# A change to a kernel

A Trainium2 kernel in Tile. Each change is traced through the code before it is run; then its result is given, and at the end why.

## The inputs

From the reference program:

~~~python
D_MODEL = 1024
BATCH = 1
SEQ = 4096
DEPTH = 1
D_MIX = D_MODEL
ATT_HEADS = 8
ATT_HEAD_DIM = 64
ATT_WIDTH = ATT_HEADS * ATT_HEAD_DIM
KV_LATENT = 128
IDX_HEADS = 8
IDX_DIM = 32
TOPK_MAX = 256
Q_BLOCK = 128
SSM_WIDTH = D_MIX - ATT_WIDTH
GROUP_CH = 16
N_GROUPS = SSM_WIDTH // GROUP_CH
STATE = 64
DT_MIN = 0.001
DT_MAX = 0.1
LN_EPS = 1e-5
RMS_EPS = 1e-6
DEEPNORM_ALPHA = (2 * DEPTH) ** 0.25
DEEPNORM_BETA = (8 * DEPTH) ** -0.25
SPLITS = (ATT_WIDTH, KV_LATENT, IDX_HEADS * IDX_DIM, IDX_DIM, IDX_HEADS, ATT_WIDTH, SSM_WIDTH, SSM_WIDTH)
D_IN = sum(SPLITS)
kernel_name = 'hymba_dsa_s5_deepnorm_trunk'
_drawn_inputs = setup_inputs
def setup_inputs(seed: int = 0) -> dict:
    key = jax.random.key(seed)
    ks = jax.random.split(key, 19)
    f = jnp.float32
    L = DEPTH
    nrm = jax.random.normal
    x = nrm(ks[0], (BATCH, SEQ, D_MODEL), f)
    w_in = nrm(ks[1], (L, D_MODEL, D_IN), f) * (D_MODEL ** -0.5)
    kv_norm_g = 1.0 + 0.1 * nrm(ks[2], (L, KV_LATENT), f)
    w_uk = nrm(ks[3], (L, ATT_HEADS, KV_LATENT, ATT_HEAD_DIM), f) * (KV_LATENT ** -0.5)
    w_uv = nrm(ks[4], (L, ATT_HEADS, KV_LATENT, ATT_HEAD_DIM), f) * (KV_LATENT ** -0.5) * DEEPNORM_BETA
    log_dt = jax.random.uniform(ks[5], (L, N_GROUPS), f, minval=math.log(DT_MIN), maxval=math.log(DT_MAX))
    n = jnp.arange(STATE, dtype=f)
    a_re = -0.5 + 0.01 * nrm(ks[6], (L, N_GROUPS, STATE), f)
    a_im = jnp.pi * n + 0.01 * nrm(ks[7], (L, N_GROUPS, STATE), f)
    b_re = nrm(ks[8], (L, N_GROUPS, STATE, GROUP_CH), f) * ((2 * GROUP_CH) ** -0.5)
    b_im = nrm(ks[9], (L, N_GROUPS, STATE, GROUP_CH), f) * ((2 * GROUP_CH) ** -0.5)
    c_re = nrm(ks[10], (L, N_GROUPS, GROUP_CH, STATE), f) * ((2 * STATE) ** -0.5)
    c_im = nrm(ks[11], (L, N_GROUPS, GROUP_CH, STATE), f) * ((2 * STATE) ** -0.5)
    d_skip = nrm(ks[12], (L, N_GROUPS, GROUP_CH), f)
    w_glu = nrm(ks[13], (L, SSM_WIDTH, 2 * SSM_WIDTH), f) * (SSM_WIDTH ** -0.5)
    b_glu = 0.01 * nrm(ks[14], (L, 2 * SSM_WIDTH), f)
    w_out = nrm(ks[15], (L, D_MIX, D_MODEL), f) * (D_MIX ** -0.5) * DEEPNORM_BETA
    ln_g = 1.0 + 0.1 * nrm(ks[16], (L, D_MODEL), f)
    ln_b = 0.01 * nrm(ks[17], (L, D_MODEL), f)
    return {'x': x, 'w_in': w_in, 'kv_norm_g': kv_norm_g, 'w_uk': w_uk, 'w_uv': w_uv,
            'log_dt': log_dt, 'a_re': a_re, 'a_im': a_im, 'b_re': b_re, 'b_im': b_im,
            'c_re': c_re, 'c_im': c_im, 'd_skip': d_skip, 'w_glu': w_glu, 'b_glu': b_glu,
            'w_out': w_out, 'ln_g': ln_g, 'ln_b': ln_b}
def setup_inputs(seed=0):
    import zlib
    import numpy as np
    out = dict(_drawn_inputs(seed))
    spreads = {}
    factors = {'kv_norm_g': 8.0,
     'w_uk': 3.473,
     'w_uv': 2.896,
     'log_dt': 64.0,
     'a_re': 64.0,
     'a_im': 64.0,
     'b_re': 64.0,
     'b_im': 64.0,
     'c_re': 64.0,
     'c_im': 64.0,
     'b_glu': 64.0,
     'ln_b': 5.794}
    for name, (base, spread) in spreads.items():
        noise = np.random.default_rng([zlib.crc32(name.encode()), seed]).standard_normal(out[name].shape)
        drawn = base * np.exp(spread * noise) if base else spread * noise
        out[name] = __import__('jax').numpy.asarray(drawn.astype(out[name].dtype))
    for name, factor in factors.items():
        out[name] = (out[name] * factor).astype(out[name].dtype)
    return out
~~~

## The kernel

This version passes the check below. Parts that the changes do not touch are left out, as marked.

~~~python
import math
from contextlib import ExitStack
import concourse.bass as bass
import concourse.tile as tile
from concourse import mybir
from concourse._compat import with_exitstack
from concourse.masks import make_identity
import concourse._compat as _compat
def _quiet(name, *args, **kwargs):
    pass
_compat.warn_once_per_call_stack = _quiet
_compat.log.warn_once_per_call_stack = _quiet
bass.log.warn_once_per_call_stack = _quiet
FT = mybir.dt.float32
FR = mybir.dt.float32r
BF = mybir.dt.bfloat16
I32 = mybir.dt.int32
AF = mybir.ActivationFunctionType
OP = mybir.AluOpType
AX = mybir.AxisListType
PSUM = bass.MemoryType.PSUM
DRAM = bass.MemoryType.DRAM
P = 128
S = 4096
D = 1024
KD = D // P
NT = S // P
C = 512
NCH = S // C
HEADS = 8
HD = 64
NSEL = 256
G = 32
GC = 16
ST = 64
L = 8
NK = S // L
BIG = 2.0 ** 100
OUTSIDE = -2.0 ** 90
SPARE = -2.0 ** 95
# ... lines 41 to 43 left out
AIM = NSEL - 4.5
# ... lines 45 to 47 left out
OFF_Q, OFF_CKV, OFF_QI, OFF_KW, OFF_GA, OFF_U, OFF_GS = 0, 512, 640, 896, 936, 1448, 1960
# ... lines 49 to 53 left out
def ft(ap):
    return ap.bitcast(FT)
# ... lines 56 to 61 left out
):
    nc = tc.nc
    PE, DVE, ACT, POOL, SP = nc.tensor, nc.vector, nc.scalar, nc.gpsimd, nc.sync
    consts = ctx.enter_context(tc.tile_pool(name="consts", bufs=1))
    dram = ctx.enter_context(tc.tile_pool(name="dram", bufs=1, space=DRAM))
    def split(hi, lo, src, scale=1.0):
        ACT.activation(hi, src, AF.Copy, scale=scale)
        if scale == 1.0:
            DVE.tensor_tensor(lo, src, ft(hi), op=OP.subtract)
        else:
            DVE.scalar_tensor_tensor(lo, src, scale, ft(hi), op0=OP.mult, op1=OP.subtract)
    def mm3(ps, lh, ll, rh, rl, first, last):
        PE.matmul(ps, lh, rh, start=first, stop=False)
        PE.matmul(ps, lh, rl, start=False, stop=False)
        PE.matmul(ps, ll, rh, start=False, stop=last)
    ident = consts.tile([P, P], FT, name="ident")
    make_identity(nc, ident)
    ones = consts.tile([P, P], FT, name="ones")
# ... lines 80 to 82 left out
    POOL.affine_select(out=capm, in_=capm, pattern=[[-1, P]], compare_op=OP.is_ge, fill=OUTSIDE, base=0,
                       channel_multiplier=1)
    kvg = consts.tile([P, 1], FT, name="kvg")
    SP.dma_start(kvg, kv_g[0].rearrange("(p o) -> p o", o=1))
    epsr = consts.tile([P, 1], FT, name="epsr")
    DVE.memset(epsr, RMS_EPS)
    bigc = consts.tile([P, 1], FT, name="bigc")
    DVE.memset(bigc, BIG)
    epsl = consts.tile([P, 1], FT, name="epsl")
    DVE.memset(epsl, LN_EPS)
    qT_d = dram.tile([512, S], FT, name="qT_d")
    ga_d = dram.tile([512, S], FT, name="ga_d")
    gs_d = dram.tile([512, S], FT, name="gs_d")
    u_d = dram.tile([512, L, NK], FT, name="u_d")
# ... lines 97 to 103 stand in the diff
    k_d = dram.tile([HEADS, P, S], FT, name="k_d")
    o_d = dram.tile([HEADS, P, S], FT, name="o_d")
    w_v = w_in[0].rearrange("(k p) e -> p k e", p=P)
# ... lines 107 to 124 stand in the diff
    spare = one.tile([P, 8], FT, name="spare")
    DVE.memset(spare, SPARE)
    neg1 = one.tile([P, 1], FT, name="neg1")
    DVE.memset(neg1, -1.0)
    half1 = one.tile([P, 1], FT, name="half1")
    DVE.memset(half1, 0.5)
    zc = one.tile([P, NT], FT, name="zc")
    gc = one.tile([P, NT], FT, name="gc")
    ic = one.tile([P, NT], FT, name="ic")
    fl = one.tile([P, NT], FT, name="fl")
    sdl = one.tile([P, NT], FT, name="sdl")
    DVE.memset(fl, 0.0)
    DVE.memset(sdl, 1.0)
    with ExitStack() as ph:
# ... lines 139 to 142 left out
        POOL.iota(n_, pattern=[[P, NT]], base=1, channel_multiplier=1, allow_small_or_imprecise_dtypes=True)
        DVE.tensor_scalar(n_, n_, float(NSEL + 1), None, op0=OP.max)
        DVE.reciprocal(p_, n_)
        DVE.tensor_scalar(p_, p_, AIM, None, op0=OP.mult)
        DVE.tensor_scalar(q_, p_, -1.0, 1.0, op0=OP.mult, op1=OP.add)
        DVE.tensor_tensor(q_, p_, q_, op=OP.min)
        ACT.activation(t_, q_, AF.Ln)
        ACT.activation(t_, t_, AF.Sqrt, scale=-2.0)
        DVE.tensor_scalar(q_, t_, 0.04481, 0.99229, op0=OP.mult, op1=OP.add)
        DVE.tensor_tensor(q_, q_, t_, op=OP.mult)
        DVE.tensor_scalar(q_, q_, 1.0, None, op0=OP.add)
        DVE.reciprocal(q_, q_)
        DVE.tensor_scalar(a_, t_, 0.27061, 2.30753, op0=OP.mult, op1=OP.add)
        DVE.tensor_tensor(a_, a_, q_, op=OP.mult)
        DVE.tensor_tensor(zc, t_, a_, op=OP.subtract)
        DVE.tensor_scalar(m_, p_, 0.5, -2.0, op0=OP.is_gt, op1=OP.mult)
        DVE.tensor_scalar(m_, m_, 1.0, None, op0=OP.add)
        DVE.tensor_tensor(zc, zc, m_, op=OP.mult)
        DVE.tensor_tensor(a_, zc, zc, op=OP.mult)
        ACT.activation(a_, a_, AF.Exp, scale=-0.5)
        DVE.scalar_tensor_tensor(ic, a_, 1.0 / math.sqrt(2 * math.pi), n_, op0=OP.mult, op1=OP.mult)
        DVE.reciprocal(gc, ic)
    def score(i, dst, tie):
        W = P * (i + 1)
        a = i % 2
        qst = wk.tile([P, HEADS, P], FR, name="qst")
        POOL.dma_start(qst, qs_d[i // 2, :, :, a * P:(a + 1) * P])
        for s0 in range(0, W, 1024):
            n = min(1024, W - s0)
            for h in range(HEADS):
                r = wk.tile([P, 1024], FT, name="relu", bufs=4)
                for q0 in range(0, n, C):
                    m = min(C, n - q0)
                    nn = (m + 255) // 256 * 256
                    pi = psi.tile([P, C], FT, name="ps_i")
                    PE.matmul(pi[:, :nn], qst[:, h, :], kst[:, s0 + q0:s0 + q0 + nn], start=True, stop=True)
                    ACT.activation(r[:, q0:q0 + m], pi[:, :m], AF.Relu)
                o = dst[:, s0:s0 + n]
# ... lines 181 to 188 stand in the diff
        SP.dma_start(mask_d[i * P:(i + 1) * P, :W], m[:, :W])
    def causal_only(i):
        W = P * (i + 1)
        m = wk.tile([P, S + 16], BF, name="m", bufs=1)
        if W > P:
            DVE.memset(m[:, :W - P], 0.0)
        DVE.tensor_scalar(m[:, W - P:W], capm, 0.0, BIG, op0=OP.is_lt, op1=OP.mult)
        store_mask(i, m)
    def buffers(group):
        per = 2 if P * (group[-1] + 1) <= S // 2 else 1
        out = []
        for k, i in enumerate(group):
            if k % per == 0:
                b = wk.tile([P, S + 16], FT, name="acc", bufs=4)
# ... lines 203 to 283 stand in the diff
        for i, v in zip(group, xs):
            score(i, v, False)
        def count(dst, thr, op):
            for k, i in enumerate(group):
                W = P * (i + 1)
                junk = wk.tile([P, S], mybir.dt.uint8, name="junk_d", bufs=1)
                t = thr if isinstance(thr, float) else thr[:, k:k + 1]
                DVE.tensor_scalar(junk[:, :W], xs[k][:, :W], t, None, op0=op, op1=OP.add,
                                  accum_out=dst[:, k:k + 1])
        cnt = wk.tile([P, 4], FT, name="s_1")[:, :n]
        ints = wk.tile([P, 5, 4], I32, name="ints")
        key, flip, cand, fb, upd = (ints[:, r, :n] for r in range(5))
        DVE.memset(key, 0)
        count(cnt, 0.0, OP.is_ge)
        DVE.tensor_scalar(flip, cnt, NSEL - 0.5, -1.0, op0=OP.is_lt, op1=OP.mult)
        for b in range(30, -1, -1):
            DVE.tensor_scalar(cand, key, 1 << b, None, op0=OP.bitwise_or)
            DVE.tensor_tensor(fb, cand, flip, op=OP.bitwise_xor)
            count(cnt, ft(fb), OP.is_ge)
            DVE.tensor_scalar(upd, cnt, NSEL - 0.5, None, op0=OP.is_ge)
            DVE.copy_predicated(key, upd, cand)
        DVE.tensor_tensor(fb, key, flip, op=OP.bitwise_xor)
        thr = ft(fb)
        count(cnt, thr, OP.is_gt)
        DVE.tensor_scalar(cnt, cnt, -1.0, float(NSEL), op0=OP.mult, op1=OP.add)
        for k, i in enumerate(group):
            W = P * (i + 1)
            v = xs[k][:, :W]
            eq = wk.tile([P, S], mybir.dt.uint8, name="junk_d", bufs=1)[:, :W]
            m = wk.tile([P, S + 16], BF, name="m", bufs=1)
            cum = m.bitcast(mybir.dt.int16)[:, :W]
            DVE.tensor_scalar(eq, v, thr[:, k:k + 1], None, op0=OP.is_equal)
            DVE.tensor_tensor_scan(cum, eq, eq, 0.0, op0=OP.add, op1=OP.max)
            DVE.scalar_tensor_tensor(eq, cum, cnt[:, k:k + 1], eq, op0=OP.is_le, op1=OP.mult)
            DVE.scalar_tensor_tensor(m[:, :W], v, thr[:, k:k + 1], eq, op0=OP.is_gt, op1=OP.add)
            DVE.tensor_scalar(m[:, :W], m[:, :W], 0.5, BIG, op0=OP.is_lt, op1=OP.mult)
            store_mask(i, m)
    with ExitStack() as ph:
        xp = ph.enter_context(tc.tile_pool(name="p_x", bufs=1))
        wp = ph.enter_context(tc.tile_pool(name="p_w", bufs=2))
        sm = ph.enter_context(tc.tile_pool(name="p_s", bufs=1))
        pst = ph.enter_context(tc.tile_pool(name="p_t", bufs=4, space=PSUM))
        selh = sm.tile([P, 4, P], FR, name="selh")
        sell = sm.tile([P, 4, P], FR, name="sell")
        kselh = sm.tile([P, P], FR, name="kselh")
        ksell = sm.tile([P, P], FR, name="ksell")
        for t in (selh, sell, kselh, ksell):
            DVE.memset(ft(t), 0.0)
        for h in range(4):
            for r in range(4):
                dst = selh if r < 2 else sell
                DVE.tensor_copy(dst[:, h, 32 * r:32 * r + 32], ident[:, 32 * h:32 * h + 32])
# ... lines 336 to 389 stand in the diff
                            split(st[:, :, 0:HD], st[:, :, HD:P], ps[:, hs])
                            SP.dma_start(v_d[hs, :, 4 * c + a, :].rearrange("h p v -> p h v"), ft(st))
# ... lines 392 to 398 stand in the diff
                    split(qh, ql, ps, 32 ** -0.5)
                    for h in range(4):
                        p2 = pst.tile([P, C], FT, name="ps_x")
                        PE.matmul(p2, selh[:, h, :], qh, start=True, stop=False)
                        PE.matmul(p2, sell[:, h, :], ql, start=False, stop=True)
                        st = sm.tile([P, C], FT, name="st", bufs=3)
                        ACT.activation(st, p2, AF.Copy)
                        SP.dma_start(qs_d[2 * c:2 * c + 2, :, 4 * j + h, :].rearrange("a p t -> p a t"),
                                     st.rearrange("p (a t) -> p a t", a=2))
                elif n == "kw":
                    kwf = sm.tile([P, C], FT, name="st", bufs=3)
                    DVE.tensor_copy(kwf, ps)
                    kh = sm.tile([P, C], FR, name="qh")
                    kl = sm.tile([P, C], FR, name="ql")
                    split(kh, kl, ps)
                    p2 = pst.tile([P, C], FT, name="ps_x")
                    PE.matmul(p2, kselh, kh, start=True, stop=False)
                    PE.matmul(p2, ksell, kl, start=False, stop=True)
                    ACT.activation(kst[:, cs], p2, AF.Copy)
                    p2 = pst.tile([P, C], FT, name="ps_x")
                    for a in range(4):
                        PE.transpose(p2[:, a * P:(a + 1) * P], kwf[:, a * P:(a + 1) * P], ident)
                    ACT.activation(wi[:, 4 * c:4 * c + 4, :], p2.rearrange("p (a b) -> p a b", a=4)[:, :, 32:40],
                                   AF.Copy, scale=HEADS ** -0.5)
                elif n == "ckv":
                    craw = sm.tile([P, C], FT, name="st", bufs=3)
                    ACT.activation(craw, ps, AF.Copy)
# ... lines 426 to 435 stand in the diff
                    rows = slice(j * P, (j + 1) * P)
                    if n == "u":
                        ACT.activation(st.rearrange("p (t k) -> p t k", t=L),
                                       ps.rearrange("p (k t) -> p t k", t=L), AF.Copy)
                        SP.dma_start(u_d[rows, :, c * C // L:(c + 1) * C // L],
                                     st.rearrange("p (t k) -> p t k", t=L))
                        continue
                    if n == "q":
                        ACT.activation(st, ps, AF.Copy, scale=-HD ** -0.5)
                    else:
                        ACT.activation(st, ps, AF.Silu)
                    dst = {"q": qT_d, "ga": ga_d, "gs": gs_d}[n]
                    SP.dma_start(dst[rows, cs], st)
        def parameters():
            room = [wk.tile([P, S + 16], FT, name="acc", bufs=4) for _ in range(2)]
            at = [0, 0]
            def new(*shape, dtype=FT, parts=P):
                n = math.prod(shape)
                r = 0 if at[0] + n <= S else 1
                v = room[r][:parts, at[r]:at[r] + n]
                at[r] += n
                assert at[r] <= S
                if dtype != FT:
                    v = v.bitcast(dtype)
                if len(shape) == 2:
                    v = v.rearrange("p (a b) -> p a b", a=shape[0])
                if len(shape) == 3:
                    v = v.rearrange("p (a b c) -> p a b c", a=shape[0], b=shape[1])
                return v
# ... lines 465 to 475 left out
                ps = pst.tile([P, C], FT, name="ps_x")
# ... lines 477 to 519 left out
            p1, p2, p3 = 6.28125, 1.9340515136718750e-3, 1.2556659146019e-06
# ... lines 521 to 590 left out
            DVE.tensor_tensor(t6, Br, bc(fi), op=OP.mult)
            DVE.tensor_tensor(col("BBs"), col("BBs"), t6, op=OP.subtract)
            cnat = new(2, 2, ST)
            for j in range(4):
                g8 = slice(8 * j, 8 * j + 8)
                for dst, src in ((cnat[:, 0, 0], c_re), (cnat[:, 0, 1], c_im), (cnat[:, 1, 0], c_im),
                                 (cnat[:, 1, 1], c_re)):
                    SP.dma_start(dst, src[0, g8].rearrange("g c p -> (g c) p"))
                for v, dst in enumerate((col("Cn"), col("Cs"))):
                    ps = pst.tile([P, C], FT, name="ps_x")
                    PE.transpose(ps[:, :P], cnat[:, v].rearrange("p a b -> p (a b)"), ident)
                    o, i_ = dst[:, g8], ps[:, :P].rearrange("p (g c) -> p g c", g=8)
                    if v == 0:
                        DVE.tensor_scalar(o, i_, nsgn, None, op0=OP.mult)
# ... lines 605 to 649 stand in the diff
    DVE.tensor_copy(jm[:, 0:64], ident[:, 64:128])
    DVE.tensor_copy(jm[:, 64:128], ident[:, 0:64])
    class Batch:
        def __init__(self, b):
            self.b = b
            self.pk = mt.tile([P, GH, NPK], FT, name="pk")
            SP.dma_start(self.pk, pk_d[b * GH:(b + 1) * GH].rearrange("g p k -> p g k"))
            self.U = mt.tile([P, GH, NK], FT, name="U")
            SP.dma_start(self.U, self.rows(u_d))
            self.M1 = s5o.tile([P, GH, GC, L], FT, name="M1")
            self.CA = s5o.tile([P, GH, GC, L + 1], FT, name="CA")
            self.RM = mt.tile([P, GH, P], FT, name="RM")
            self.Tz = mt.tile([P, GH, P], FT, name="Tz")
            self.X = mt.tile([P, GH, NK + 1], FT, name="X")
            POOL.memset(self.X[:, :, 0:1], 0.0)
            tt = POOL.tensor_tensor
            for dst, u, pu, v, pv, n, op in ((self.M1, "BB", "PRr", "BBs", "PIr", L, OP.add),
                                             (self.CA, "Cn", "PR", "Cs", "PI", L + 1, OP.subtract)):
                shape = [P, GH, GC, n]
# ... lines 669 to 678 left out
            shape = [P, GH, P]
# ... lines 680 to 699 left out
        def kernels(self):
# ... lines 701 to 714 left out
            shape = [P, GH, P]
            POOL.tensor_tensor(t9, ident[:, None, :].to_broadcast(shape), self.col("D").to_broadcast(shape),
                               op=OP.mult)
# ... lines 718 to 729 left out
        def blocks(self):
# ... lines 731 to 736 left out
            for k, first in rounds:
                d = 1 << k
                n = (P - first) // (2 * d) + 1
                new, old = (slice(f, f + (n - 1) * 2 * d + 1, 2 * d) for f in (first, first - d))
                shape = [P, 2, GH, n]
# ... lines 742 to 770 left out
    def all_steps():
        batches = [Batch(0), Batch(1)]
        before = None
        for b in range(NB):
# ... lines 775 to 779 left out
            if before:
                for step in before:
                    yield step
                    for _ in range(S5_GAPS[1]):
                        yield None
                if b + 1 < NB:
                    batches.append(Batch(b + 1))
                for _ in range(S5_GAPS[2]):
                    yield None
            before = second
        for _ in range(S5_GAPS[2]):
            yield None
        for step in before:
            yield step
# ... lines 794 to 800 stand in the diff
    with ExitStack() as ph:
        kp = ph.enter_context(tc.tile_pool(name="a_h", bufs=5))
        qp = ph.enter_context(tc.tile_pool(name="a_q", bufs=2))
        wk = ph.enter_context(tc.tile_pool(name="a_k", bufs=2))
        ps_s = ph.enter_context(tc.tile_pool(name="a_s", bufs=3, space=PSUM))
        ps_t = ph.enter_context(tc.tile_pool(name="a_t", bufs=3, space=PSUM))
        ps_o = ph.enter_context(tc.tile_pool(name="a_o", bufs=1, space=PSUM))
        KT, V, Q = {}, {}, {}
        def load_kv(h, k):
            KT[h, k] = kp.tile([P, 1024], FR, name="KT")
            POOL.dma_start(KT[h, k], k_d[h, :, k * 1024:(k + 1) * 1024])
            V[h, k] = kp.tile([P, 8, P], FR, name="V")
            POOL.dma_start(V[h, k], v_d[h, :, 8 * k:8 * k + 8, :])
# ... lines 814 to 822 left out
        class Pair:
# ... lines 824 to 830 left out
            def start(self, a, k):
                W, i, s0 = self.W[a], 2 * self.j + a, k * C
# ... lines 833 to 842 left out
            def score(self, a, k):
                h, j, W = self.h, self.j, self.W[a]
                if k * C % PW == 0:
                    self.start(a, k)
                mx = self.mx[:, a]
                QH, QL = Q[h, j // 4]
                qs = slice((j % 4) * 256 + a * P, (j % 4) * 256 + (a + 1) * P)
                s0 = k * C
                n = min(C, W - s0)
                nn = (n + 255) // 256 * 256
                ps = ps_s.tile([P, C], FT, name="ps_s")
                kk = KT[h, s0 // 1024][:, s0 % 1024:s0 % 1024 + nn]
                PE.matmul(ps[:, :nn], QH[:, qs], kk, start=True, stop=False)
                PE.matmul(ps[:, :nn], QL[:, qs], kk, start=False, stop=True)
                o = slice(s0 % PW, s0 % PW + n)
                DVE.tensor_tensor_reduce(self.sc[a][-1][:, o], ps[:, :n], self.mb[a][:, o], 1.0, TOP, OP.add, OP.min,
                                         mx[:, k:k + 1])
                nch = self.nch[a]
                if k == nch - 1:
                    nm = mx[:, 0:1]
                    if nch > 1:
                        nm = mx[:, 8:9]
                        DVE.tensor_reduce(nm, mx[:, :nch], axis=AX.X, op=OP.min)
                    self.exps[a] = [(nm, r, e0) for r, e0 in enumerate(range(0, W, PW))]
# ... lines 867 to 884 left out
                pl_ = wk.tile([P, 2, 256], FR, name="pl", bufs=4)
# ... lines 886 to 907 left out
        waiting = []
# ... lines 909 to 911 left out
        def exp_next(force=False):
            if waiting and (force or waiting[0][0] <= done):
                _, p, a = waiting.pop(0)
                p.exp(a)
        def score_next():
# ... lines 917 to 928 left out
            if k == p.nch[a] - 1:
                waiting.extend((done + HOLD, p, a) for _ in p.exps[a])
        def glu_weights():
# ... lines 932 to 934 left out
            wgp = ctx.enter_context(tc.tile_pool(name="g_w", bufs=1, side="right", reuse_waits="tile"))
            wgh = wgp.tile([P, 4, D], FR, name="wgh")
            wgl = wgp.tile([P, 4, D], FR, name="wgl")
            with tc.tile_pool(name="g_s", bufs=1, side="right", reuse_waits="tile") as st:
# ... lines 939 to 947 left out
        for n, p in enumerate(pairs):
            following = ends[min(n + 2, len(pairs))] - ends[n + 1]
            values += [(p, b, ends[n + 1] + LEAD + following * b // p.nb) for b in range(0, p.nb, 2)]
        with tc.manual_schedule(engines={PE_E, DVE_E, ACT_E}):
            for n in range(-AHEAD, len(values)):
                if n + AHEAD < len(values):
                    p, b, want = values[n + AHEAD]
                    more = False
# ... lines 956 to 978 left out
    with ExitStack() as ph:
        H = C // 2
        NH = S // H
        pool = lambda name, bufs: ph.enter_context(tc.tile_pool(name=name, bufs=bufs, reuse_waits="tile"))
        wk, wp, ld = pool("o_k", 2), pool("o_w", 1), pool("o_l", 1)
# ... lines 984 to 990 left out
        M = {}
# ... lines 992 to 1003 left out
            gs = wk.tile([P, 4, H], FT, name="gs")
            SP.dma_start(gs, gs_d[:, cs].rearrange("(e p) t -> p e t", p=P))
            ga = wk.tile([P, 4, H], FT, name="ga")
# ... lines 1007 to 1041 left out
                xs = wk.tile([P, D], FT, name="xs")
# ... lines 1043 to 1053 left out
                mv = wk.tile([P, 2], FT, name="mv")
# ... lines 1055 to 1076 left out
                    ws = wk.tile([P, D], FT, name="xs")
# ... lines 1078 to 1088 left out
def kernel(**inputs):
# ... lines 1090 to 1096 left out
    for name in _INS:
        a = _np.ascontiguousarray(inputs[name])
        arrays[f"in_{name}_dram"] = a
        args.append(nc.dram_tensor(f"in_{name}_dram", a.shape, _mybir.dt.from_np(a.dtype), kind="ExternalInput").ap())
    for i, (shape, dtype) in enumerate(_OUTS):
        dt = _mybir.dt.from_np(_np.dtype(dtype))
        args.append(nc.dram_tensor(f"out_{i}_dram", shape, dt, kind="ExternalOutput").ap())
# ... lines 1104 to 1108 left out
~~~

## The check

Each version is built for the chip and then run in the instruction-level simulator with its race detector on. The run must end, and the outputs must be finite and agree with the reference within bounds. A version can fail by a data race, a semaphore race, a deadlock, NaN or inf, wrong values, a read of memory that it has not written, or a refusal by the build. The simulator fills memory that was never written with NaN and refuses most reads of bytes that still belong to an earlier tile. Tile gives a tile its slot at its first write; tiles of one tag take their slots in the order in which the code first writes them, while other ready work may be reordered; a deadlock over slots is found when the kernel is built. The race detector takes semaphore waits and drains, with what follows from them, as order. Queue order serves between TensorE's matmuls and transposes, except in the row-tile case below; on another engine it does not order a compute instruction's write after an earlier compute instruction's read, whatever the distance. It also counts as data races, when nothing orders them, two engines on one PSUM bank and 32-partition quadrant, reads included; two matmuls from different row tiles of one tiling mode into one bank and quadrant; and two Pool instructions in which different Q7 cores both read or both write the same 16 partitions, the cores being counted from each operand's start partition. A wait on an engine's compute instruction covers its earlier compute instructions. Most reads of SBUF or PSUM bytes last written under another tensor's name are refused, padding included.

## Change 1, to the kernel above

~~~diff
--- before.py
+++ after.py
@@ -97,7 +97,7 @@
     y_d = dram.tile([512, L, NK], FT, name="y_d")
     c_d = dram.tile([P, S], FT, name="c_d")
     pk_d = dram.tile([G, P, NPK], FT, name="pk_d")
-    w_d = dram.tile([22, P, 2, KD, P], FT, name="w_d")
+    w_d = dram.tile([21, P, 2, KD, P], FT, name="w_d")
     qs_d = dram.tile([NT // 2, P, HEADS, 2 * P], FT, name="qs_d")
     mask_d = dram.tile([S, S], BF, name="mask_d")
     v_d = dram.tile([HEADS, P, NT, P], FT, name="v_d")
@@ -107,18 +107,21 @@
     x_v = x[0].rearrange("(a p) d -> p a d", p=P)
     COLS = ([("kw", 0, OFF_KW), ("qi", 0, OFF_QI), ("qi", 1, OFF_QI + P), ("ckv", 0, OFF_CKV)]
             + [("u", j, OFF_U + P * j) for j in range(4)] + [("q", j, OFF_Q + P * j) for j in range(4)]
-            + [("ga", j, OFF_GA + P * j) for j in range(4)] + [("gs", j, OFF_GS + P * j) for j in range(4)] + [("kk", 0, 0), ("vv", 0, 0)])
-    GROUPS = [[i, i + 1] for i in range(2, 16, 2)] + [[i] for i in range(16, NT)]
+            + [("ga", j, OFF_GA + P * j) for j in range(4)] + [("gs", j, OFF_GS + P * j) for j in range(4)] + [("kv", 0, 0)])
+    GROUPS = [[i, i + 1] for i in range(2, NT, 2)]
     ORDER = GROUPS[:7] + GROUPS[:6:-1]
+    SB, XB, KB = 4, 3, 8
+    PEN = 2048
     PAT = "DA"
+    PPEN = range(0, 0)
     idxs = ctx.enter_context(ExitStack())
     one = idxs.enter_context(tc.tile_pool(name="i_one", bufs=1))
     wk = idxs.enter_context(tc.tile_pool(name="i_wk", bufs=2))
     psi = idxs.enter_context(tc.tile_pool(name="i_ps", bufs=4, space=PSUM))
     kst = one.tile([P, S], FR, name="kst")
     wi = one.tile([P, NT, HEADS], FT, name="wi")
-    tieb = one.tile([P, S], BF, name="tieb")
-    POOL.iota(tieb, pattern=[[1, S]], base=0, channel_multiplier=0, allow_small_or_imprecise_dtypes=True)
+    tieb = one.tile([P, S // 8], FT, name="tieb")
+    POOL.iota(tieb, pattern=[[8, S // 8]], base=0, channel_multiplier=0, allow_small_or_imprecise_dtypes=True)
     DVE.tensor_scalar(tieb, tieb, -TIE, None, op0=OP.mult)
     slot = one.tile([P, 8], FT, name="slot")
     POOL.iota(slot, pattern=[[1, 8]], base=0, channel_multiplier=0, allow_small_or_imprecise_dtypes=True)
@@ -181,8 +184,11 @@
                 if h == 0 and not tie:
                     DVE.tensor_scalar(o, r[:, :n], wi[:, i, h:h + 1], None, op0=OP.mult)
                 else:
-                    DVE.scalar_tensor_tensor(o, r[:, :n], wi[:, i, h:h + 1], tieb[:, s0:s0 + n] if h == 0 else o,
-                                             op0=OP.mult, op1=OP.add)
+                    more, r = o, r[:, :n]
+                    if h == 0:
+                        o, r = (q.rearrange("p (a b) -> p a b", b=8) for q in (o, r))
+                        more = tieb[:, s0 // 8:(s0 + n) // 8, None].to_broadcast([P, n // 8, 8])
+                    DVE.scalar_tensor_tensor(o, r, wi[:, i, h:h + 1], more, op0=OP.mult, op1=OP.add)
         DVE.tensor_tensor(dst[:, W - P:W], dst[:, W - P:W], capm, op=OP.min)
     def store_mask(i, m):
         W = P * (i + 1)
@@ -203,81 +209,97 @@
             o = (k % per) * (S // 2 + 8)
             out.append(b[:, o:o + P * (i + 1) + 8])
         return out
-    def select(i, v):
-        W = P * (i + 1)
-        score(i, v, True)
-        def new(name, k=1):
-            return wk.tile([P, k], FT, name=name, bufs=6)
-        st, mv = new("s_st", 6), new("s_mv", 2)
-        DVE.bn_stats(st, v[:, :min(C, P * i)])
-        DVE.bn_aggr(mv, st)
+    def select(group):
+        n, i0 = len(group), group[0]
+        tiles = [(k, i, v, P * (i + 1)) for (k, i), v in zip(enumerate(group), buffers(group))]
+        def new(name, *shape):
+            return wk.tile([P, *shape], FT, name=f"{name}{n}", bufs=SB)
         tt, ts = POOL.tensor_tensor, POOL.tensor_scalar
-        sd = sdl[:, i:i + 1]
-        z, gr, ir = (q[:, i:i + 1] for q in (zc, gc, ic))
-        tt(sd, mv[:, 1:2], half1, op=OP.pow)
-        AB, T, M, X = new("s_ab", 4), new("s_t", 2), new("s_m", 6), new("s_x", 4)
-        d, e, f, m = new("s_d", 2), new("s_e"), new("s_f"), new("s_n")
-        th, ct = T[:, 0:1], T[:, 1:2]
-        two = [P, 2, 2]
-        M2, X2 = (q.rearrange("p (a b) -> p a b", b=2) for q in (M, X))
-        T2 = T[:, None, :].to_broadcast(two)
-        ts(th, z, sd, mv[:, 0:1], op0=OP.mult, op1=OP.add)
+        st, mv = new("s_st", n, 6), new("s_mv", n, 2)
+        for k, i, v, W in tiles:
+            score(i, v, True)
+            DVE.bn_stats(st[:, k], v[:, :min(C, P * i)])
+            DVE.bn_aggr(mv[:, k], st[:, k])
+        sd, z, gr, ir = (q[:, i0:i0 + n] for q in (sdl, zc, gc, ic))
+        tt(sd, mv[:, :, 1], half1.to_broadcast([P, n]), op=OP.pow)
+        AB, T, M, X = new("s_ab", 2, 2, n), new("s_t", 2, n), new("s_m", 3, n), new("s_x", 2, 2, n)
+        d, e, f, m = new("s_d", 2, n), new("s_e", n), new("s_f", n), new("s_n", n)
+        th, ct = T[:, 0], T[:, 1]
+        four = [P, 2, 2, n]
+        T4 = T[:, None].to_broadcast(four)
+        M4, N4 = (M[:, r:r + 2, None, :].to_broadcast(four) for r in range(2))
+        tt(th, z, sd, op=OP.mult)
+        tt(th, th, mv[:, :, 0], op=OP.add)
+        engines = [PAT[i % len(PAT)] for i in group]
         for it in range(ROUNDS):
-            if PAT[i % len(PAT)] == "A":
-                junk = wk.tile([P, S], mybir.dt.int8, name="junk_a", bufs=1)
-                ACT.activation(junk[:, :W], v[:, :W], AF.Sign, scale=-1.0, bias=th, accum_out=ct)
-                ts(ct, ct, -(W - 2 * AIM), -0.5, op0=OP.add, op1=OP.mult)
-            else:
-                junk = wk.tile([P, S], mybir.dt.uint8, name="junk_d", bufs=1)
-                DVE.tensor_scalar(junk[:, :W], v[:, :W], th, None, op0=OP.is_ge, op1=OP.add, accum_out=ct)
-                ts(ct, ct, -AIM, None, op0=OP.add)
-            ts(M[:, 0:2], ct.to_broadcast([P, 2]), 4.0, None, op0=OP.is_ge)
-            ts(M[:, 2:4], ct.to_broadcast([P, 2]), 4.0, None, op0=OP.is_lt)
+            for (k, i, v, W), eng in zip(tiles, engines):
+                if eng == "A":
+                    junk = wk.tile([P, S], mybir.dt.int8, name="junk_a", bufs=1)
+                    ACT.activation(junk[:, :W], v[:, :W], AF.Sign, scale=-1.0, bias=th[:, k:k + 1],
+                                   accum_out=ct[:, k:k + 1])
+                    ts(ct[:, k:k + 1], ct[:, k:k + 1], -(W - 2 * AIM), -0.5, op0=OP.add, op1=OP.mult)
+                else:
+                    junk = wk.tile([P, S], mybir.dt.uint8, name="junk_d", bufs=1)
+                    DVE.tensor_scalar(junk[:, :W], v[:, :W], th[:, k:k + 1], None, op0=OP.is_ge, op1=OP.add,
+                                      accum_out=ct[:, k:k + 1])
+                    ts(ct[:, k:k + 1], ct[:, k:k + 1], -AIM, None, op0=OP.add)
+            ts(M[:, 0], ct, 4.0, None, op0=OP.is_ge)
+            ts(M[:, 1], ct, 4.0, None, op0=OP.is_lt)
             if it == 0:
                 tt(e, sd, gr, op=OP.mult)
-                ts(f, ct, e, 4.0, op0=OP.mult, op1=OP.mult)
+                tt(f, ct, e, op=OP.mult)
+                ts(f, f, 4.0, None, op0=OP.mult)
                 tt(f, f, th, op=OP.add)
-                ts(e, ct, 4.0, 0.4, op0=OP.is_ge, op1=OP.mult)
-                ts(e, e, -0.2, None, op0=OP.add)
-                ts(AB[:, 0:1], e, sd, f, op0=OP.mult, op1=OP.add)
+                ts(e, M[:, 0], 0.4, -0.2, op0=OP.mult, op1=OP.add)
+                tt(m, e, sd, op=OP.mult)
+                tt(AB[:, 0, 0], m, f, op=OP.add)
                 tt(e, e, ir, op=OP.mult)
                 ts(f, ct, -3.0, None, op0=OP.mult)
-                tt(AB[:, 1:2], f, e, op=OP.subtract)
-                POOL.tensor_copy(AB[:, 2:4], AB[:, 0:2])
-            ts(M[:, 4:6], ct.to_broadcast([P, 2]), 4.0, None, op0=OP.is_ge)
-            tt(X2, T2, M2[:, 0:2], op=OP.mult)
-            tt(AB, AB, M[:, 2:6], op=OP.mult)
+                tt(AB[:, 0, 1], f, e, op=OP.subtract)
+                POOL.tensor_copy(AB[:, 1], AB[:, 0])
+            ts(M[:, 2], ct, 4.0, None, op0=OP.is_ge)
+            tt(X, T4, M4, op=OP.mult)
+            tt(AB, AB, N4, op=OP.mult)
             tt(AB, AB, X, op=OP.add)
             if it == ROUNDS - 1:
                 break
-            tt(d, AB[:, 0:2], AB[:, 2:4], op=OP.subtract)
-            tt(e, d[:, 1:2], neg1, op=OP.pow)
-            ts(e, e, AB[:, 1:2], 0.04, op0=OP.mult, op1=OP.max)
-            ts(e, e, 0.96, d[:, 0:1], op0=OP.min, op1=OP.mult)
-            tt(th, AB[:, 0:1], e, op=OP.subtract)
+            tt(d, AB[:, 0], AB[:, 1], op=OP.subtract)
+            tt(e, d[:, 1], neg1.to_broadcast([P, n]), op=OP.pow)
+            tt(e, e, AB[:, 0, 1], op=OP.mult)
+            ts(e, e, 0.04, 0.96, op0=OP.max, op1=OP.min)
+            tt(e, e, d[:, 0], op=OP.mult)
+            tt(th, AB[:, 0, 0], e, op=OP.subtract)
             if it == 1:
-                ts(e, AB[:, 2:3], 0.0, None, op0=OP.is_gt)
-                ts(m, AB[:, 0:1], 0.0, e, op0=OP.is_lt, op1=OP.mult)
+                ts(e, AB[:, 1, 0], 0.0, None, op0=OP.is_gt)
+                ts(m, AB[:, 0, 0], 0.0, None, op0=OP.is_lt)
+                tt(m, m, e, op=OP.mult)
                 ts(m, m, -1.0, 1.0, op0=OP.mult, op1=OP.add)
                 tt(th, th, m, op=OP.mult)
             if it == 2:
-                ts(m, AB[:, 2:3], 0.0, None, op0=OP.is_equal)
+                ts(m, AB[:, 1, 0], 0.0, None, op0=OP.is_equal)
                 ts(e, m, -1.0, 1.0, op0=OP.mult, op1=OP.add)
                 ts(m, m, -TIE * 8192, None, op0=OP.mult)
-                ts(th, th, e, m, op0=OP.mult, op1=OP.add)
-        ts(e, AB[:, 3:4], -1.0, NSEL - AIM, op0=OP.mult, op1=OP.add)
-        mk = wk.tile([P, S + 16], BF, name="m", bufs=1)
-        top = new("s_top", 8)
-        tm = wk.tile([P, 8], I32, name="s_tm")
-        DVE.tensor_scalar(mk[:, :W], v[:, :W], AB[:, 2:3], -BIG, op0=OP.is_ge, op1=OP.mult)
-        POOL.tensor_tensor(v[:, :W], v[:, :W], mk[:, :W], op=OP.add)
-        POOL.memset(v[:, W:W + 8], SPARE)
-        DVE.max(top, v[:, :W])
-        DVE.tensor_scalar(tm, slot, e, None, op0=OP.is_ge)
-        DVE.copy_predicated(top, tm, spare)
-        DVE.match_replace(out=mk[:, :W + 8], in_to_replace=top, in_values=v[:, :W + 8], imm_value=-BIG)
-        ACT.activation(mk[:, :W], mk[:, :W], AF.Relu, bias=bigc, accum_out=fl[:, i:i + 1])
-        store_mask(i, mk)
+                tt(th, th, e, op=OP.mult)
+                tt(th, th, m, op=OP.add)
+        ts(e, AB[:, 1, 1], -1.0, NSEL - AIM, op0=OP.mult, op1=OP.add)
+        for k, i, v, W in tiles:
+            mk = wk.tile([P, S + 16], BF, name="m", bufs=1)
+            top = wk.tile([P, 8], FT, name="s_top", bufs=6)
+            tm = wk.tile([P, 8], I32, name="s_tm")
+            eng = POOL if i in PPEN else DVE
+            for c0 in range(0, W, PEN):
+                c1 = min(c0 + PEN, W)
+                if c0 == 0 or i in PPEN:
+                    c2 = c1 if i in PPEN else W
+                    eng.tensor_scalar(mk[:, c0:c2], v[:, c0:c2], AB[:, 1, 0, k:k + 1], -BIG, op0=OP.is_ge, op1=OP.mult)
+                POOL.tensor_tensor(v[:, c0:c1], v[:, c0:c1], mk[:, c0:c1], op=OP.add)
+            POOL.memset(v[:, W:W + 8], SPARE)
+            DVE.max(top, v[:, :W])
+            DVE.tensor_scalar(tm, slot, e[:, k:k + 1], None, op0=OP.is_ge)
+            DVE.copy_predicated(top, tm, spare)
+            DVE.match_replace(out=mk[:, :W + 8], in_to_replace=top, in_values=v[:, :W + 8], imm_value=-BIG)
+            ACT.activation(mk[:, :W], mk[:, :W], AF.Relu, bias=bigc, accum_out=fl[:, i:i + 1])
+            store_mask(i, mk)
     def select_any(group):
         n = len(group)
         xs = buffers(group)
@@ -336,54 +358,58 @@
         for r in range(4):
             dst = kselh if r % 2 == 0 else ksell
             DVE.tensor_copy(dst[:, 32 * r:32 * r + 32], ident[:, 0:32])
-        def sweep(c, cols):
+        X = {}
+        def prepare(c):
+            X[c] = []
+            for k in range(KD):
+                xs = xp.tile([P, 4, P], FT, name="xs", bufs=XB)
+                SP.dma_start(xs, x_v[:, 4 * c:4 * c + 4, k * P:(k + 1) * P])
+                ps = pst.tile([P, 4, P], FT, name="ps_x")
+                for a in range(4):
+                    PE.transpose(ps[:, a, :], xs[:, a, :], ident)
+                xk = xp.tile([P, 2, C], FR, name="xk", bufs=KB)
+                split(xk[:, 0], xk[:, 1], ps.rearrange("p a t -> p (a t)"))
+                X[c].append(xk)
+        def sweep(c, cols, following):
             cs = slice(c * C, (c + 1) * C)
-            xh = xp.tile([P, KD, C], FR, name="xh")
-            xl = xp.tile([P, KD, C], FR, name="xl")
-            for a in range(4):
-                xs = xp.tile([P, D], FT, name="xs", bufs=2)
-                SP.dma_start(xs, x_v[:, 4 * c + a, :])
-                for k in range(0, KD, 4):
-                    ps = pst.tile([P, 4, P], FT, name="ps_x")
-                    for e in range(4):
-                        PE.transpose(ps[:, e, :], xs[:, (k + e) * P:(k + e + 1) * P], ident)
-                    split(xh[:, k:k + 4, a * P:(a + 1) * P], xl[:, k:k + 4, a * P:(a + 1) * P], ps)
+            xc = X[c]
             for e in cols:
                 n, j, off = COLS[e]
+                if n == "kv" and following is not None:
+                    prepare(following)
                 w = wp.tile([P, 2, KD, P], FR, name="w")
                 if c == 0:
-                    wst = xp.tile([P, D], FT, name="xs", bufs=2).rearrange("p (k e) -> p k e", k=KD)
-                    if n == "kk":
-                        for r in range(2):
-                            SP.dma_start(wst[:, :, r * HD:(r + 1) * HD], w_uk[0].rearrange("h c d -> c h d"))
-                    elif n == "vv":
-                        for r in range(2):
-                            SP.dma_start(wst[:, :, r * HD:(r + 1) * HD], w_uv[0].rearrange("h c d -> c h d"))
-                    else:
-                        SP.dma_start(wst, w_v[:, :, off:off + P])
-                    split(w[:, 0], w[:, 1], wst)
+                    for k0 in range(0, KD, 4):
+                        ks = slice(k0, k0 + 4)
+                        wst = xp.tile([P, 4, P], FT, name="xs", bufs=XB)
+                        if n == "kv":
+                            SP.dma_start(wst.rearrange("p a (b d) -> p (a b) d", b=2),
+                                         (w_uv if k0 else w_uk)[0].rearrange("h c d -> c h d"))
+                        else:
+                            SP.dma_start(wst, w_v[:, ks, off:off + P])
+                        ACT.activation(w[:, 0, ks], wst, AF.Copy)
+                        (DVE if e < 3 else POOL).tensor_tensor(w[:, 1, ks], wst, ft(w[:, 0, ks]), op=OP.subtract)
                     SP.dma_start(w_d[e], ft(w))
                 else:
                     POOL.dma_start(w, w_d[e])
-                if n == "kk":
+                if n == "kv":
                     cf = sm.tile([P, C], FT, name="sq")
                     SP.dma_start(cf, c_d[:, cs])
                     ch = sm.tile([P, C], FR, name="qh")
                     cl = sm.tile([P, C], FR, name="ql")
                     split(ch, cl, cf)
-                    for h in range(HEADS):
+                    for h in range(0, HEADS, 2):
                         ps = pst.tile([P, C], FT, name="ps_x")
-                        mm3(ps, w[:, 0, h, :], w[:, 1, h, :], ch, cl, True, True)
-                        kt = sm.tile([P, C], FT, name="st", bufs=3).bitcast(FR)
-                        ACT.activation(kt, ps, AF.Copy)
-                        DVE.tensor_tensor(kt[64:128], ps[64:128], ft(kt[64:128]), op=OP.subtract)
-                        SP.dma_start(k_d[h, :, cs], ft(kt))
-                    continue
-                if n == "vv":
+                        mm3(ps, w[:, 0, h // 2, :], w[:, 1, h // 2, :], ch, cl, True, True)
+                        kt = [sm.tile([P, C], FT, name="st", bufs=3).bitcast(FR) for _ in range(2)]
+                        split(*kt, ps)
+                        for r in range(2):
+                            SP.dma_start(k_d[h:h + 2, r * HD:(r + 1) * HD, cs], ft(kt[r]))
+                    wv = [w[:, r, 4:, :].rearrange("p k e -> p (k e)") for r in range(2)]
                     for a in range(4):
                         bs = slice(a * P, (a + 1) * P)
                         ps = pst.tile([P, HEADS, HD], FT, name="ps_x")
-                        mm3(ps, ch[:, bs], cl[:, bs], w[:, 0, :, 0:HD], w[:, 1, :, 0:HD], True, True)
+                        mm3(ps, ch[:, bs], cl[:, bs], *wv, True, True)
                         for r in range(2):
                             hs = slice(4 * r, 4 * r + 4)
                             st = sm.tile([P, 4, P], FT, name="st", bufs=3).bitcast(FR)
@@ -392,7 +418,7 @@
                     continue
                 ps = pst.tile([P, C], FT, name="ps_x")
                 for k in range(KD):
-                    mm3(ps, w[:, 0, k, :], w[:, 1, k, :], xh[:, k, :], xl[:, k, :], k == 0, k == KD - 1)
+                    mm3(ps, w[:, 0, k, :], w[:, 1, k, :], xc[k][:, 0], xc[k][:, 1], k == 0, k == KD - 1)
                 if n == "qi":
                     qh = sm.tile([P, C], FR, name="qh")
                     ql = sm.tile([P, C], FR, name="ql")
@@ -426,10 +452,17 @@
                     sq = sm.tile([P, C], FT, name="sq")
                     ACT.activation(sq, ps, AF.Square)
                     p2 = pst.tile([P, C], FT, name="ps_x")
-                    PE.matmul(p2, ones, sq, start=True, stop=True)
-                    ACT.activation(sq, p2, AF.Sqrt, scale=1.0 / P, bias=epsr)
-                    DVE.reciprocal(sq, sq)
-                    DVE.scalar_tensor_tensor(craw, craw, kvg, sq, op0=OP.mult, op1=OP.mult)
+                    for a in range(4):
+                        PE.matmul(p2[:, a:a + 1], sq[:, a * P:(a + 1) * P], ones[:, 0:1], start=True, stop=True)
+                    rn = sm.tile([P, 4], FT, name="rn")
+                    ACT.activation(rn, p2[:, 0:4], AF.Sqrt, scale=1.0 / P, bias=epsr)
+                    DVE.reciprocal(rn, rn)
+                    dg = sm.tile([P, 4, P], FT, name="sq")
+                    for a in range(4):
+                        POOL.tensor_scalar(dg[:, a, :], ident, rn[:, a:a + 1], None, op0=OP.mult)
+                    p2 = pst.tile([P, C], FT, name="ps_x")
+                    PE.matmul(p2, ones, dg.rearrange("p a b -> p (a b)"), start=True, stop=True)
+                    DVE.scalar_tensor_tensor(craw, craw, kvg, p2, op0=OP.mult, op1=OP.mult)
                     SP.dma_start(c_d[:, cs], craw)
                 else:
                     st = sm.tile([P, C], FT, name="st", bufs=3)
@@ -605,45 +638,24 @@
                     else:
                         DVE.tensor_copy(o, i_)
             SP.dma_start(pk_d.rearrange("g p k -> p g k"), pack)
+        prepare(0)
         for c in range(NCH):
-            sweep(c, range(4))
+            sweep(c, range(3), None)
+            prepare((c + 1) % NCH)
             if c == 1:
                 parameters()
         causal_only(0)
         causal_only(1)
         for g in ORDER:
-            for i, v in zip(g, buffers(g)):
-                select(i, v)
+            select(g)
         for c in range(NCH):
-            sweep(c, range(4, len(COLS)))
-    lost = one.tile([P, NT], FT, name="lost")
-    lo1 = one.tile([P, 1], FT, name="lo1")
-    lo2 = one.tile([1, 1], I32, name="lo2")
-    DVE.memset(lost, 0.0)
-    for i in range(2, NT):
-        DVE.tensor_scalar(lost[:, i:i + 1], fl[:, i:i + 1], -1.0 / BIG, float(P * (i + 1) - NSEL), op0=OP.mult,
-                          op1=OP.add)
-    DVE.tensor_tensor(lost, lost, lost, op=OP.mult)
-    DVE.tensor_scalar(sdl, sdl, 2.0 ** -70, None, op0=OP.is_lt)
-    DVE.tensor_tensor(lost, lost, sdl, op=OP.add)
-    DVE.tensor_scalar(lost, lost, 0.0625, None, op0=OP.is_gt)
-    DVE.tensor_reduce(lo1, lost, axis=AX.X, op=OP.add)
-    pl = psi.tile([P, C], FT, name="ps_i")
-    PE.matmul(pl[:1, :1], lo1, ones[:, 0:1], start=True, stop=True)
-    DVE.tensor_copy(lo2, pl[:1, :1])
-    n_lost = nc.values_load(lo2[:1, :1], min_val=0, max_val=P * NT)
-    with tc.If(n_lost != 0):
-        for g in GROUPS:
-            select_any(g)
-    idxs.close()
-    dens = ctx.enter_context(tc.tile_pool(name="dens", bufs=1))
-    den = dens.tile([P, NT, HEADS], FT, name="den")
+            sweep(c, range(3, len(COLS)), c + 1 if c + 1 < NCH else None)
     GH = 2
     NB = G // GH
     s5p = ctx.enter_context(ExitStack())
-    s5o = s5p.enter_context(tc.tile_pool(name="s_o", bufs=1, side="right"))
-    mt = s5p.enter_context(tc.tile_pool(name="s_m", bufs=2, side="right"))
-    ps5 = s5p.enter_context(tc.tile_pool(name="s_5", bufs=1, space=PSUM, side="right"))
+    s5o = s5p.enter_context(tc.tile_pool(name="s_o", bufs=1, side="right", reuse_waits="tile"))
+    mt = s5p.enter_context(tc.tile_pool(name="s_m", bufs=2, side="right", reuse_waits="tile"))
+    ps5 = s5p.enter_context(tc.tile_pool(name="s_5", bufs=1, space=PSUM, side="right", reuse_waits="tile"))
     mcol = s5o.tile([P, L], FT, name="mcol")
     DVE.tensor_reduce(mcol, ident.rearrange("p (c t) -> p t c", t=L), axis=AX.X, op=OP.add)
     jm = s5o.tile([P, P], FT, name="jm")
@@ -794,7 +806,34 @@
             for _ in range(S5_GAPS[1]):
                 yield None
     S5_GAPS = (2, 1, 20)
+    PRE = 0
     s5_steps = all_steps()
+    for step in range(PRE):
+        while not (step := next(s5_steps)):
+            pass
+        step()
+    lost = one.tile([P, NT], FT, name="lost")
+    lo1 = one.tile([P, 1], FT, name="lo1")
+    lo2 = one.tile([1, 1], I32, name="lo2")
+    DVE.memset(lost, 0.0)
+    for i in range(2, NT):
+        DVE.tensor_scalar(lost[:, i:i + 1], fl[:, i:i + 1], -1.0 / BIG, float(P * (i + 1) - NSEL), op0=OP.mult,
+                          op1=OP.add)
+    DVE.tensor_tensor(lost, lost, lost, op=OP.mult)
+    DVE.tensor_scalar(sdl, sdl, 2.0 ** -70, None, op0=OP.is_lt)
+    DVE.tensor_tensor(lost, lost, sdl, op=OP.add)
+    DVE.tensor_scalar(lost, lost, 0.0625, None, op0=OP.is_gt)
+    DVE.tensor_reduce(lo1, lost, axis=AX.X, op=OP.add)
+    pl = psi.tile([P, C], FT, name="ps_i")
+    PE.matmul(pl[:1, :1], lo1, ones[:, 0:1], start=True, stop=True)
+    DVE.tensor_copy(lo2, pl[:1, :1])
+    n_lost = nc.values_load(lo2[:1, :1], min_val=0, max_val=P * NT)
+    with tc.If(n_lost != 0):
+        for g in GROUPS:
+            select_any(g)
+    idxs.close()
+    dens = ctx.enter_context(tc.tile_pool(name="dens", bufs=1))
+    den = dens.tile([P, NT, HEADS], FT, name="den")
     wg = []
     PW, LEAD, HOLD, AHEAD, MB, SC = 1024, 5, 2, 3, 12, 16
     PE_E, DVE_E, ACT_E = (mybir.EngineType.PE, mybir.EngineType.DVE, mybir.EngineType.Activation)
~~~

### Trace

1. Hunks in order.
- `w_d` goes from 22 rows to 21.
- COLS merges `kk` and `vv` into `kv`. GROUPS become all pairs. New constants are SB, XB, KB, PEN and an empty PPEN. `tieb` becomes fp32 [P, 512].
- `score` reads the tie ramp through a broadcast.
- `select` handles a group, with small tiles named by `n`.
- `prepare` builds eight `xk` tiles per chunk, and the sweep reads them. Weights are staged in halves and the `kv` step is rewritten.
- `ckv` takes its norm through a column of sums and a diagonal.
- The sweeps become `range(3)` and `range(3, 21)`. The s5 pools open earlier with `reuse_waits`. The `lost` block moves after `all_steps()`.

2. COLS count: 4+4+4+4+4+1 = 21, so `w_d[e]` with e = 0..20 fits. Rows 0..2 are written in the first `sweep(0)` and 3..20 in the second `sweep(0)`. Chunk c = 1 reads only rows that its own range wrote at c = 0.

3. Tie ramp. `pattern=[[8, S // 8]]` gives 0, 8, ..., 4088. In `score`, is `o` still the rearranged view at h = 1? No: `o = dst[:, s0:s0 + n]` runs for each h, and `r` is a new tile for each h. At h = 0, s0 = 1024, n = 384, the slice is `tieb[:, 128:176, None]` spread to [P, 48, 8], matching `o`. Widths are multiples of 128, so 8 divides them. Ties inside a block of 8 stay equal; `max` and `match_replace` work by occurrence, and a row with a wrong count goes to `select_any` through `fl`.

4. Grouped `select`, group [2, 3]: `buffers` gives one `acc` tile with views at 0 and 2056. Group [14, 15] ends at 2056 + 2048 + 8 = 4112 = S + 16. Group [16, 17] has P*18 = 2304 > 2048, so two tiles out of four `acc` slots. Both `v` are written by `score` before `bn_stats`.

5. Bracket update. Old `M[:, 0:2]` and `M[:, 4:6]` are the `ge` mask and `M[:, 2:4]` is `lt`. New row 0 is `ge`, row 1 `lt`, row 2 `ge`. `M4` takes rows 0 and 1, so `X[:, 0] = T*ge` and `X[:, 1] = T*lt`. `N4` takes rows 1 and 2, so `AB[:, 0]` is multiplied by `lt` and `AB[:, 1]` by `ge`. This equals the old algebra. Row 2 is written before `tt(AB, AB, N4)`, and AB at `it == 0` is filled by `AB[:, 0, 0]`, `AB[:, 0, 1]` and the copy into `AB[:, 1]`. The fused scalar operations are split into pairs with the same result. The `it == 2` branch has `th*e + m` as before. Patterns have three free dimensions at most, and the Pool operands are all in SBUF.

6. Tail of `select`: PPEN is empty, so `eng` is DVE, and at c0 = 0 it writes `mk[:, 0:W]` whole. For W = 4096 the Pool add runs over [0, 2048) and [2048, 4096), covering `v`. The memset fills W..W+8 before `match_replace` reads it. `m` has one slot and each `mk` ends at `store_mask` before the next one's first write, so there is no cycle.

7. `prepare` and `xk` slots. KB = 8 and one chunk needs 8. `prepare(1)` stands after the three columns of `sweep(0)`, so every reader of the old tiles is earlier in the code. At c = 7, `prepare(0)` rewrites `X[0]` for the second pass. In the second pass `prepare(following)` stands at `kv`, after column 19 has read `xc`; the `kv` branch never reads `xc`. At c = 7 `following` is None. No slot waits for a later reader. The `xs` tag has the same 2 KiB shape in both uses.

8. Weight staging for `kv`: k0 = 0 takes `w_uk`, k0 = 4 takes `w_uv`. The view "p (a b) d" is [P, 8, 64], matching c, h, d. So `w[:, r, h // 2]` holds heads h and h+1 side by side: output rows 0..63 are head h and 64..127 head h+1. `split` leaves high parts in `kt[0]` and low parts in `kt[1]`; r = 0 goes to rows 0..63 of both heads and r = 1 to rows 64..127. That is the old layout of `k_d`. `wv` flattens chunks 4..7 to 512 columns in h*64 + d order, as `ps` expects.

9. Shape questions remain in that step. `k_d[h:h + 2, ..., cs]` is [2, 64, 512] while `kt[r]` is [128, 512]; `ps` is [P, 8, 64] while `wv` is [P, 512]. Element counts and orders agree (65536; 512 per partition). The SBUF side keeps its partitions in dim 0, as the Trainium skill's DMA page demands. Whether the builder insists on equal ranks is not shown, and the Trainium skill does not say. This stays open as a build risk.

10. `ckv`: four matmuls write `p2[:, a:a + 1]`, each with `start=True` in one bank. The Trainium skill's PSUM page says the first flag clears written-bits and not data, and no group accumulates afterwards, so all four columns survive. Column a holds sums for tokens a*128 + p. `dg[:, a, :]` is the identity times `rn[:, a]`; `ones` against it puts rn of token t on every partition. The final DVE operation has one PSUM tensor, `p2`. `dg` takes the single `sq` slot after those matmuls have read `sq`; `cf` follows later. Pool reads `ident` and `rn`, both SBUF.

11. Dependency on `c_d`: column 3 writes `c_d[:, cs]` and column 20 of the same sweep reads it. Moving `ckv` out of the first pass leaves no earlier reader; `select` needs only `kst`, `wi` and `qs_d`, from columns 0..2.

12. Space. `p_x` was 16+16+8 = 40 KiB and is 6+32 = 38 KiB; `tieb` shrinks from 8 to 2 KiB; the small tiles shrink too. Phase one therefore gets smaller. After it `p_x`, `p_w` and `p_s` are gone, and the s5 pools (printed tiles come to a few tens of KiB) sit beside `i_one` and `i_wk` on the right side. NPK and some tiles are left out, so no exact total. In PSUM `i_ps` has four banks and `p_t` has released four; the attention phase's seven printed banks and `s_5` together must fit eight, so `s_5` fits.

13. Moved `lost` block: `one` and `psi` are still open, and `idxs.close()` comes after the If. PRE is 0, so no step runs early and no `Batch` exists before the attention phase. The early left-side close passes under a right-side pool; the printed lines show no conflict of order.

14. `select_any` with pairs of wide tiles: two `acc` buffers, `ints` has four columns, n = 2. This fits.

15. Weighing: no wrong value, unwritten read or slot cycle was found. The riskiest new access is the shared `sq` slot with the bank of four starts, closed by the single-matmul groups and by the order of `dg` after `sq`. The remaining doubt is the builder's view of the unequal ranks in step 9, and the left-out sizes. The forecast is a pass.

Verdict before the run: it passes the check (chance of passing: 70 in 100).

### Result

The version passed the check.

## Why change 1 passed

A near version deadlocked:

~~~text
DeadlockException: Deadlock detected!
Tile xk_405 (needed by I-406, InstActivation from kernel.py::68) is waiting for a slot of tag 'xk' (without tag= or offset=, a tile's tag is its name) of pool 'p_x' (bufs=9); all of that tag's slots are held by xk_201, xk_211, xk_221, xk_231, xk_241, xk_251, xk_261, xk_271, xk_395.
Tile ps_x_440 (needed by I-441, InstMatmult from kernel.py::370) is waiting for a slot of tag 'ps_x' (without tag= or offset=, a tile's tag is its name) of pool 'p_t' (bufs=4); all of that tag's slots are held by ps_x_400, ps_x_410, ps_x_420, ps_x_430.
[cut]
~~~

From that version to this one (the hunks that bear on the fault; 5 others are left out):

~~~diff
--- before.py
+++ after.py
@@ -108,8 +108,8 @@
     COLS = ([("kw", 0, OFF_KW), ("qi", 0, OFF_QI), ("qi", 1, OFF_QI + P), ("ckv", 0, OFF_CKV)]
             + [("u", j, OFF_U + P * j) for j in range(4)] + [("q", j, OFF_Q + P * j) for j in range(4)]
-            + [("ga", j, OFF_GA + P * j) for j in range(4)] + [("gs", j, OFF_GS + P * j) for j in range(4)] + [("kk", 0, 0), ("vv", 0, 0)])
+            + [("ga", j, OFF_GA + P * j) for j in range(4)] + [("gs", j, OFF_GS + P * j) for j in range(4)] + [("kv", 0, 0)])
     GROUPS = [[i, i + 1] for i in range(2, NT, 2)]
     ORDER = GROUPS[:7] + GROUPS[:6:-1]
-    SB, XB, KB, EARLY = 4, 4, 9, 2
+    SB, XB, KB = 4, 3, 8
     PEN = 2048
     PAT = "DA"
@@ -377,5 +376,5 @@
             for e in cols:
                 n, j, off = COLS[e]
-                if e == cols[-EARLY] and following is not None:
+                if n == "kv" and following is not None:
                     prepare(following)
                 w = wp.tile([P, 2, KD, P], FR, name="w")
@@ -644,5 +641,6 @@
         prepare(0)
         for c in range(NCH):
-            sweep(c, range(4), c + 1 if c + 1 < NCH else None)
+            sweep(c, range(3), None)
+            prepare((c + 1) % NCH)
             if c == 1:
                 parameters()
@@ -651,35 +649,12 @@
         for g in ORDER:
             select(g)
-        prepare(0)
         for c in range(NCH):
-            sweep(c, range(4, len(COLS)), c + 1 if c + 1 < NCH else None)
-    lost = one.tile([P, NT], FT, name="lost")
-    lo1 = one.tile([P, 1], FT, name="lo1")
-    lo2 = one.tile([1, 1], I32, name="lo2")
-    DVE.memset(lost, 0.0)
-    for i in range(2, NT):
-        DVE.tensor_scalar(lost[:, i:i + 1], fl[:, i:i + 1], -1.0 / BIG, float(P * (i + 1) - NSEL), op0=OP.mult,
-                          op1=OP.add)
-    DVE.tensor_tensor(lost, lost, lost, op=OP.mult)
-    DVE.tensor_scalar(sdl, sdl, 2.0 ** -70, None, op0=OP.is_lt)
-    DVE.tensor_tensor(lost, lost, sdl, op=OP.add)
-    DVE.tensor_scalar(lost, lost, 0.0625, None, op0=OP.is_gt)
-    DVE.tensor_reduce(lo1, lost, axis=AX.X, op=OP.add)
-    pl = psi.tile([P, C], FT, name="ps_i")
-    PE.matmul(pl[:1, :1], lo1, ones[:, 0:1], start=True, stop=True)
-    DVE.tensor_copy(lo2, pl[:1, :1])
-    n_lost = nc.values_load(lo2[:1, :1], min_val=0, max_val=P * NT)
-    with tc.If(n_lost != 0):
-        for g in GROUPS:
-            select_any(g)
-    idxs.close()
-    dens = ctx.enter_context(tc.tile_pool(name="dens", bufs=1))
-    den = dens.tile([P, NT, HEADS], FT, name="den")
+            sweep(c, range(3, len(COLS)), c + 1 if c + 1 < NCH else None)
     GH = 2
     NB = G // GH
     s5p = ctx.enter_context(ExitStack())
-    s5o = s5p.enter_context(tc.tile_pool(name="s_o", bufs=1, side="right"))
-    mt = s5p.enter_context(tc.tile_pool(name="s_m", bufs=2, side="right"))
-    ps5 = s5p.enter_context(tc.tile_pool(name="s_5", bufs=1, space=PSUM, side="right"))
+    s5o = s5p.enter_context(tc.tile_pool(name="s_o", bufs=1, side="right", reuse_waits="tile"))
+    mt = s5p.enter_context(tc.tile_pool(name="s_m", bufs=2, side="right", reuse_waits="tile"))
+    ps5 = s5p.enter_context(tc.tile_pool(name="s_5", bufs=1, space=PSUM, side="right", reuse_waits="tile"))
     mcol = s5o.tile([P, L], FT, name="mcol")
     DVE.tensor_reduce(mcol, ident.rearrange("p (c t) -> p t c", t=L), axis=AX.X, op=OP.add)
~~~

The place that could most easily have broken is the reuse of the `xk` slots. One chunk needs KD = 8 tiles, KB = 8 gives exactly 8 slots, and the `mm3` matmuls of every column but `kv` read `xc[k]`. In the passing code no `prepare` stands before a reader of the tiles it replaces. In the first pass `prepare((c + 1) % NCH)` follows the whole `sweep(c, range(3), None)`. In the second pass `if n == "kv" and following is not None` puts it at the last column, whose branch never reads `xc`.

The near version used `e == cols[-EARLY]` with EARLY = 2 on `range(4)`, so `prepare` stood before columns 2 and 3, which still read `xc`. It had nine slots. Eight are held by xk_201 to xk_271, the ninth by xk_395, the first tile of the next chunk; xk_405 waits. The held slots can free only after the later columns' matmuls. Those need a `ps_x` slot, and the four are held by ps_x_400 to ps_x_430, likely `prepare`'s transposes, which wait for `xk`. ps_x_440 is asked for by a matmul at line 370, where `prepare` has its transposes, while a column's matmuls stand in `mm3`; so it too is a tile of `prepare`. Tiles of one tag are first written in code order, so the column's own `ps_x` tile comes after all of these and cannot pass them.

The rule comes from the check's text on slots, and the message shows the cycle. In the near version's second pass `cols[-2]` was `kk`, which reads no `xc`.

On a chip. No chip run of this version is shown, and a pass in the simulator leaves that open.

The trace in hindsight. Step 7 decided it: it placed each `prepare` after the last reader of `xc`, in both passes, and counted 8 slots for 8 tiles. It did not follow the `ps_x` slots, which form the other half of the near version's cycle. The pass settles step 9's doubt for the builder: the unequal ranks of `k_d[h:h + 2, ...]` against `kt[r]`, and of `ps` against `wv`, were accepted and gave right values. It also settles that the left-out sizes of step 12 fit. Step 12 inferred the room for `s_5` from the attention phase's banks without seeing its tiles, and step 13 on freed memory rested on builder behaviour that is not printed.

To carry over. When a change prefetches the next chunk's tiles inside a loop that still reads the current ones, check that every reader of the old tiles stands earlier in the code, or that the slots hold both sets, or that the remaining readers can run while the prefetch waits for its slots. Check as well whether the remaining readers need a slot of another tag, such as a PSUM tag, that the prefetch fills first.
